# Transformer decoder layer: biased causal attention, gated feed-forward, two layer norms

A Trainium2 kernel in Tile, and a series of changes to it. Each change is traced through the code, then its result is given.

Weights stream from HBM into `raw` tiles, and ScalarE and VectorE split each one into a float32r part `hi` and a remainder `lo`, so that three matmuls per k-tile add up a near-fp32 product in a PSUM bank. The list `blocks` fixes the order of the matmul blocks for the sections `Q`, `WO`, `FU` and `DN`; `before` and `after` hang the evacuations, attention steps, layer norms and loads on numbered blocks. The relative bias is built once by a one-hot matmul, stored in the DRAM tile `rows`, and read back skewed by `load_bias` so that `at_s` can add it and the causal mask to the logits. All buffers are pool tiles, among them 36 slots of tag `p4`, 12 of `s2`, 16 of `tiny` and 8 PSUM banks. Semaphores come from the tracked reads and writes of these tiles, and a tile waits at its first write until a slot of its tag is free.

## The inputs

The reference program's inputs, by name, type and shape:

~~~text
x: float32 [1, 256, 2048]
rel_bias: float32 [32, 16]
moba_w_qkv: float32 [1, 2048, 6144]
moba_w_o: float32 [1, 2048, 2048]
swa_w_qkv: float32 [0, 2048, 2560]
swa_sinks: float32 [0, 16]
swa_w_o: float32 [0, 2048, 2048]
nsa_w_in: float32 [0, 2048, 5168]
nsa_cmp_pos: float32 [0, 2, 32, 128]
nsa_cmp_w1: float32 [0, 2, 4096, 256]
nsa_cmp_w2: float32 [0, 2, 256, 128]
nsa_w_o: float32 [0, 2048, 2048]
mla_w_down: float32 [0, 2048, 1088]
mla_q_norm: float32 [0, 512]
mla_kv_norm: float32 [0, 512]
mla_w_uq: float32 [0, 512, 3072]
mla_w_ukv: float32 [0, 512, 4096]
mla_w_o: float32 [0, 2048, 2048]
ln1_g: float32 [1, 2048]
ln1_b: float32 [1, 2048]
ffn_w_gate: float32 [1, 2048, 5632]
ffn_w_up: float32 [1, 2048, 5632]
ffn_w_down: float32 [1, 5632, 2048]
ln2_g: float32 [1, 2048]
ln2_b: float32 [1, 2048]
~~~

## The kernel

This version passes the check below.

~~~python
import math
from contextlib import ExitStack
import numpy as np
import concourse.bass as bass
import concourse.tile as tile
from concourse import mybir
from concourse._compat import with_exitstack
F = mybir.dt.float32
R = mybir.dt.float32r
AF = mybir.ActivationFunctionType
OP = mybir.AluOpType
P = 128
S = 256
D = 2048
H = 16
HD = 128
FF = 5632
NB = 32
MAXD = 128
ALPHA = 2.0 ** 0.25
EPS = 1e-5
CW = 512
BIG = -3.0e38
RL = 384
P4 = 36
RAW = 6
S2 = 12
SKEW_WO = 3
SKEW_F = 4
SKEW_D = 3
AHEAD = 3
WARM = 9
EARLY = {0: -1, 1: 0, 2: 1, 3: 2}
@with_exitstack
def decoder_layer(ctx: ExitStack, tc: tile.TileContext, x, xt, rel_bias, w_qkv, w_o, g1, b1, gb1,
                  w_gate, w_up, w_down, g2, b2, c_ident, c_hot, c_mask, out):
    nc = tc.nc
    const = ctx.enter_context(tc.tile_pool(name="const", bufs=1))
    sb = ctx.enter_context(tc.tile_pool(name="sb", bufs=1))
    ps = ctx.enter_context(tc.tile_pool(name="ps", bufs=8, space=bass.MemoryType.PSUM))
    dr = ctx.enter_context(tc.tile_pool(name="dr", bufs=1, space=bass.MemoryType.DRAM))
    ctx.enter_context(tc.manual_schedule())
    def p4(shape, dt, name):
        return sb.tile(shape, dt, tag="p4", bufs=P4, name=name)
    def s2(shape, dt, name):
        return sb.tile(shape, dt, tag="s2", bufs=S2, name=name)
    def tiny(shape, name):
        return sb.tile(shape, F, tag="tiny", bufs=16, name=name)
    def bank(name):
        return ps.tile([P, CW], F, tag="b", bufs=8, name=name)
    def f32(t):
        return t.bitcast(F)
    def split(hi, lo, src):
        nc.scalar.activation(hi, src, AF.Copy)
        nc.vector.tensor_tensor(lo, src, f32(hi), op=OP.subtract)
    class Sec:
        def __init__(self, name, chunks, npair, lhs):
            self.name, self.chunks, self.npair, self.lhs = name, chunks, npair, lhs
            self.acc = {}
            self.pieces = {}
            self.raws = {}
    xT = [tuple(p4([P, 4, S], R, f"x{n}{q}") for n in "hl") for q in range(4)]
    x_raw = {}
    def load_x(p, ks):
        if p not in x_raw:
            x_raw[p] = s2([P, 2, S], F, f"xr{p}")
        nc.sync.dma_start(x_raw[p][:, ks, :], xt[p][:, ks, :])
    def split_x(p, ks):
        hi, lo = xT[p // 2]
        a = 2 * (p % 2)
        split(hi[:, a + ks.start:a + ks.stop, :], lo[:, a + ks.start:a + ks.stop, :], x_raw[p][:, ks, :])
    ident = const.tile([P, P], F, name="ident")
    zero = const.tile([P, CW], mybir.dt.bfloat16, name="zero")
    nc.vector.memset(zero, 0.0)
    wb = bank("warm")
    for _ in range(WARM):
        nc.tensor.matmul(wb, zero[:, :P], zero, start=True, stop=True)
    hot = const.tile([NB, RL], F, name="hot")
    tab = const.tile([NB, H], F, name="tab")
    msk = const.tile([H, RL], F, name="msk")
    mhalf = const.tile([P, 1], F, name="mhalf")
    nc.gpsimd.memset(mhalf, -0.5)
    gbT = const.tile([P, 32], F, name="gbT")
    rows = dr.tile([H, RL], F, name="rows")
    bias_t = {}
    def load_small():
        for t, src in ((hot, c_hot), (tab, rel_bias), (msk, c_mask), (ident, c_ident), (gbT, gb1)):
            nc.sync.dma_start(t, src)
    def make_bias():
        pb = bank("pb")
        nc.tensor.matmul(pb[:H, :RL], tab, hot, start=True, stop=True)
        rs = const.tile([H, RL], F, name="rs")
        nc.vector.tensor_tensor(rs, pb[:H, :RL], msk, op=OP.add)
        nc.gpsimd.dma_start(rows, rs)
    def load_bias(g):
        t = sb.tile([P, 4, 2 * P], F, tag="bias", bufs=2, name=f"bias{g}")
        src = bass.AP(tensor=rows.tensor, offset=rows.offset + 4 * g * RL,
                      ap=[[1, P], [RL, 4], [1, 2 * P]])
        nc.gpsimd.dma_start(t, src)
        bias_t[g] = t
    def x_lhs(kt, m):
        hi, lo = xT[kt // 4]
        return hi[:, kt % 4, m * P:(m + 1) * P], lo[:, kt % 4, m * P:(m + 1) * P]
    oT = {}
    def o_lhs(kt, m):
        hi, lo = oT[kt // 4]
        return hi[:, kt % 4, m * P:(m + 1) * P], lo[:, kt % 4, m * P:(m + 1) * P]
    x1T = {}
    def x1_lhs(kt, m):
        hi, lo = x1T[m, kt // 8]
        return hi[:, kt % 8, :], lo[:, kt % 8, :]
    hS = {}
    def h_lhs(kt, m):
        hi, lo = hS[kt // 4]
        return hi[:, kt % 4, m * P:(m + 1) * P], lo[:, kt % 4, m * P:(m + 1) * P]
    Q = [Sec(f"q{g}", [(w_qkv, 4 * i + g) for i in range(3)], 8, x_lhs) for g in range(4)]
    WO = [Sec(f"o{i}", [(w_o, 2 * i + c) for c in range(2)], 8, o_lhs) for i in range(2)]
    NF = FF // CW
    FU = [Sec(f"f{i}", [(w_gate, i), (w_up, i)], 8, x1_lhs) for i in range(NF)]
    DN = Sec("d", [(w_down, c) for c in range(4)], FF // (2 * P), h_lhs)
    blocks, ticks = [], {}
    def add(sec, pairs, m, chunks=None, ks=(0, 1)):
        blocks.append((sec, pairs, m, range(len(sec.chunks)) if chunks is None else chunks, ks))
        return len(blocks) - 1
    def alternate(sec, a, b):
        for p in range(a, b):
            add(sec, [p], 0)
            add(sec, [p], 1)
    for k in range(2):
        for m in range(2):
            add(Q[0], [0], m, ks=[k])
    alternate(Q[0], 1, 8)
    for s in Q[1:]:
        alternate(s, 0, 8)
    alternate(WO[0], 0, 8)
    k = 8 - SKEW_WO
    alternate(WO[1], 0, k)
    wo_t = [[add(WO[1], list(range(k, 8)), m, [c]) for c in range(2)] for m in range(2)]
    f0_t = [[add(FU[0], [p], m) for p in range(SKEW_F)] for m in range(2)]
    alternate(FU[0], SKEW_F, 8)
    for s in FU[1:]:
        alternate(s, 0, 8)
    k = DN.npair - SKEW_D
    alternate(DN, 0, k)
    dn_p = list(range(k, DN.npair))
    dn_t = [[add(DN, dn_p, m, [c]) for c in range(4)] for m in range(2)]
    first, last = {}, {}
    for t, (s, pairs, m, *_) in enumerate(blocks):
        for p in pairs:
            first.setdefault((s.name, p), t)
        last[s.name, m] = t
    start = {k: t - AHEAD for k, t in first.items()}
    for p, t in EARLY.items():
        start["f0", p] = wo_t[0][0] + t
    order = sorted(((start[s.name, p], first[s.name, p], s, p) for s in [*Q, *WO, *FU, DN] for p in range(s.npair) if s is not Q[0] or p),
                   key=lambda v: (v[1], v[3]))
    def load_piece(s, p, c):
        w, col = s.chunks[c]
        r = sb.tile([P, 2, CW], F, tag="raw", bufs=RAW, name=f"r_{s.name}_{p}_{c}")
        src = w[p, col]
        if s is not Q[0] or p:
            nc.sync.dma_start(r, src)
        s.raws[p, c] = r, src
    def split_piece(s, p, c):
        if (p, c) not in s.raws:
            load_piece(s, p, c)
        r, _ = s.raws.pop((p, c))
        hi = p4([P, 2, CW], R, f"wh_{s.name}_{p}_{c}")
        lo = p4([P, 2, CW], R, f"wl_{s.name}_{p}_{c}")
        split(hi, lo, r)
        s.pieces[p, c] = (hi, lo)
    def block(s, pairs, m, chunks, ks):
        for c in chunks:
            if (m, c) not in s.acc:
                s.acc[m, c] = bank(f"acc_{s.name}_{m}_{c}")
        nk = 2 * s.npair
        for p in pairs:
            for k in ks:
                kt = 2 * p + k
                lh, ll = s.lhs(kt, m)
                for c in chunks:
                    hi, lo = s.pieces[p, c]
                    a = s.acc[m, c]
                    nc.tensor.matmul(a, lh, hi[:, k, :], start=kt == 0, stop=False)
                    nc.tensor.matmul(a, lh, lo[:, k, :], start=False, stop=False)
                for c in chunks:
                    hi, lo = s.pieces[p, c]
                    nc.tensor.matmul(s.acc[m, c], ll, hi[:, k, :], start=False, stop=kt == nk - 1)
    SC = HD ** -0.5
    grp = {}
    def qkv_evac(g, m):
        s = Q[g]
        if m == 0:
            grp[g] = (p4([P, 2, CW], F, f"qn{g}"), p4([P, 2, CW], F, f"kn{g}"),
                      p4([P, 2, CW], R, f"vh{g}"), p4([P, 2, CW], R, f"vl{g}"))
        qn, kn, vh, vl = grp[g]
        nc.scalar.activation(qn[:, m, :], s.acc[m, 0], AF.Copy, scale=SC)
        nc.vector.tensor_copy(kn[:, m, :], s.acc[m, 1])
        split(vh[:, m, :], vl[:, m, :], s.acc[m, 2])
    att = {}
    def at_t1(h):
        g, j = divmod(h, 4)
        qn, kn, _, _ = grp[g]
        b = bank("t1")
        for i, (t, m) in enumerate(((qn, 0), (qn, 1), (kn, 0), (kn, 1))):
            nc.tensor.transpose(out=b[:, i * P:(i + 1) * P], in_=t[:, m, j * P:(j + 1) * P], identity=ident)
        hi, lo = s2([P, CW], R, "qkh"), s2([P, CW], R, "qkl")
        split(hi, lo, b)
        att[h] = [hi, lo]
    def at_s(h):
        g, j = divmod(h, 4)
        hi, lo = att[h]
        b = bank("lg")
        for qs, o, n in ((slice(P, 2 * P), 0, 2 * P), (slice(0, P), 2 * P, P)):
            ks = slice(2 * P, 2 * P + n)
            for i, (a, c) in enumerate(((hi, hi), (hi, lo), (lo, hi))):
                nc.tensor.matmul(b[:, o:o + n], a[:, qs], c[:, ks], start=i == 0, stop=i == 2)
        sc = s2([P, 3 * P], F, "sc")
        mx = tiny([P, 2], "mx")
        bt = bias_t[g]
        nc.vector.tensor_tensor_reduce(out=sc[:, :2 * P], in0=b[:, :2 * P], in1=bt[:, j, ::-1], scale=1.0,
                                       scalar=BIG, op0=OP.add, op1=OP.max, accum_out=mx[:, 0:1])
        nc.vector.tensor_tensor_reduce(out=sc[:, 2 * P:], in0=b[:, 2 * P:3 * P], in1=bt[:, j, P - 1::-1], scale=1.0,
                                       scalar=BIG, op0=OP.add, op1=OP.max, accum_out=mx[:, 1:2])
        nm = tiny([P, 2], "nm")
        nc.vector.tensor_scalar(nm, mx, -1.0, None, op0=OP.mult)
        sm = tiny([P, 2], "sm")
        nc.scalar.activation(sc[:, :2 * P], sc[:, :2 * P], AF.Exp, bias=nm[:, 0:1], accum_out=sm[:, 0:1])
        nc.scalar.activation(sc[:, 2 * P:], sc[:, 2 * P:], AF.Exp, bias=nm[:, 1:2], accum_out=sm[:, 1:2])
        att[h] = [sc, sm]
    def at_n(h):
        sc, sm = att[h]
        rs = tiny([P, 2], "rs")
        nc.vector.tensor_scalar(rs, sm, 1e-30, None, op0=OP.max)
        nc.vector.reciprocal(rs, rs)
        nc.vector.tensor_scalar(sc[:, :2 * P], sc[:, :2 * P], rs[:, 0:1], None, op0=OP.mult)
        nc.vector.tensor_scalar(sc[:, 2 * P:], sc[:, 2 * P:], rs[:, 1:2], None, op0=OP.mult)
    def at_t2(h):
        sc, _ = att[h]
        b = bank("t2")
        for i, o in enumerate((2 * P, 0, P)):
            nc.tensor.transpose(out=b[:, i * P:(i + 1) * P], in_=sc[:, o:o + P], identity=ident)
        hi, lo = s2([P, 3 * P], R, "pth"), s2([P, 3 * P], R, "ptl")
        split(hi, lo, b[:, :3 * P])
        att[h] = [hi, lo]
    def at_o(h):
        g, j = divmod(h, 4)
        hi, lo = att.pop(h)
        _, _, vh, vl = grp[g]
        if j == 0:
            oT[g] = (p4([P, 4, S], R, f"oh{g}"), p4([P, 4, S], R, f"ol{g}"))
        b = bank("ov")
        js = slice(j * P, (j + 1) * P)
        n = 0
        for m, o, ks, w in ((0, 0, 0, 2 * P), (1, P, 2 * P, P)):
            for a, c in ((vh, hi), (vh, lo), (vl, hi)):
                nc.tensor.matmul(b[:, o:o + w], a[:, m, js], c[:, ks:ks + w], start=n == 0, stop=n == 5)
                n += 1
        oh, ol = oT[g]
        split(oh[:, j, :], ol[:, j, :], b[:, :S])
    def att_steps(g):
        steps = []
        for a in (4 * g, 4 * g + 2):
            b = a + 1
            one = [[(at_t1, a)], [(at_t1, b)], [(at_s, a)], [(at_s, b), (at_n, a)],
                   [(at_n, b), (at_t2, a)], [(at_t2, b)], [(at_o, a)], [(at_o, b)]]
            if g == 3:
                one = [one[0] + one[1], one[2], one[3], one[4][:1], one[4][1:], one[5], one[6] + one[7]]
            steps += one
        return steps
    y_t, ln = {}, {}
    def load_ln(gam, bet, name):
        ts = []
        for v in (gam, bet):
            pair = [p4([P, 1024], F, f"{name}{i}") for i in range(2)]
            for i, t in enumerate(pair):
                nc.sync.dma_start(t, bass.AP(tensor=v.tensor, offset=v.offset + i * 1024,
                                               ap=[[0, P], [1, 1024]]))
            ts.append(pair)
        ln["p"] = ts
    def reload_x():
        for m in range(2):
            for h in range(2):
                t = p4([P, 1024], F, f"y{m}{h}")
                nc.sync.dma_start(t, x[m * P:(m + 1) * P, h * 1024:(h + 1) * 1024])
                y_t[m, h] = t
    def ych(m, c):
        return y_t[m, c // 2][:, (c % 2) * CW:(c % 2 + 1) * CW]
    def pch(i, c):
        return ln["p"][i][c // 2][:, (c % 2) * CW:(c % 2 + 1) * CW]
    def residual(acc, m, c):
        if c == 0:
            ln["st", m] = sb.tile([P, 4, 6], F, tag="st", bufs=2, name="st")
        nc.vector.scalar_tensor_tensor(ych(m, c), ych(m, c), ALPHA, acc, op0=OP.mult, op1=OP.add)
        nc.vector.bn_stats(ln["st", m][:, c, :], ych(m, c))
    def ln_stats(m):
        mv = tiny([P, 2], "mv")
        nc.vector.bn_aggr(mv, ln["st", m])
        ve = tiny([P, 1], "ve")
        nc.vector.tensor_scalar(ve, mv[:, 1:2], EPS, None, op0=OP.add)
        rstd = tiny([P, 1], "rstd")
        nc.gpsimd.tensor_tensor(rstd, ve, mhalf, op=OP.pow)
        ln["mv", m], ln["r", m] = mv, rstd
    def ln_scale(m, c):
        y = ych(m, c)
        nc.vector.tensor_scalar(y, y, ln["mv", m][:, 0:1], ln["r", m], op0=OP.subtract, op1=OP.mult)
    def ln1_t(m, c):
        if c % 2 == 0:
            x1T[m, c // 2] = (p4([P, 8, P], R, "x1h"), p4([P, 8, P], R, "x1l"))
        src = ych(m, c)
        b = bank("tr")
        t = s2([P, CW], F, "x1f")
        for j in range(4):
            js = slice(j * P, (j + 1) * P)
            nc.tensor.transpose(out=b[:, js], in_=src[:, js], identity=ident)
        for j in range(4):
            js = slice(j * P, (j + 1) * P)
            k = 4 * c + j
            g, s = gbT[:, k:k + 1], gbT[:, 16 + k:17 + k]
            if j < 3:
                nc.scalar.activation(t[:, js], b[:, js], AF.Identity, scale=g, bias=s)
            else:
                nc.vector.tensor_scalar(t[:, js], b[:, js], g, s, op0=OP.mult, op1=OP.add)
        hi, lo = x1T[m, c // 2]
        a = 4 * (c % 2)
        split(hi[:, a:a + 4, :], lo[:, a:a + 4, :], t.rearrange("p (j c) -> p j c", j=4))
    def ln1_affine(m, c):
        y = ych(m, c)
        nc.vector.tensor_tensor(y, y, pch(0, c), op=OP.mult)
        nc.vector.tensor_tensor(y, y, pch(1, c), op=OP.add)
    def ln2_a(m, c):
        y = ych(m, c)
        nc.vector.scalar_tensor_tensor(y, y, ln["mv", m][:, 0:1], pch(0, c), op0=OP.subtract, op1=OP.mult)
    def ln2_b(m, c, eng):
        y = ych(m, c)
        if eng is nc.vector:
            eng.scalar_tensor_tensor(y, y, ln["r", m], pch(1, c), op0=OP.mult, op1=OP.add)
        else:
            nc.scalar.activation(y, y, AF.Identity, scale=ln["r", m])
            eng.tensor_tensor(y, y, pch(1, c), op=OP.add)
        nc.sync.dma_start(out[m * P:(m + 1) * P, c * CW:(c + 1) * CW], y)
    hn, hT = {}, {}
    def gate_evac(i, m):
        s = FU[i]
        sg = s2([P, CW], F, "sg")
        nc.scalar.activation(sg, s.acc[m, 0], AF.Silu)
        t = s2([P, CW], F, "hn")
        nc.vector.tensor_tensor(t, s.acc[m, 1], sg, op=OP.mult)
        hn[i, m] = t
    def gate_t(i, m):
        if m == 0:
            hT[i] = p4([P, 4, S], F, f"hT{i}")
        b = bank("ht")
        t = hn.pop((i, m))
        for j in range(4):
            nc.tensor.transpose(out=b[:, j * P:(j + 1) * P], in_=t[:, j * P:(j + 1) * P], identity=ident)
        nc.scalar.activation(hT[i][:, :, m * P:(m + 1) * P], b.rearrange("p (j c) -> p j c", j=4), AF.Copy)
    def split_h(i):
        t = hT.pop(i)
        hi, lo = p4([P, 4, S], R, f"hh{i}"), p4([P, 4, S], R, f"hl{i}")
        split(hi, lo, t)
        hS[i] = (hi, lo)
    pre, post = {}, {}
    def before(t, f, *a):
        pre.setdefault(t, []).append((f, a))
    def after(t, f, *a):
        post.setdefault(t, []).append((f, a))
    after(6, load_small)
    after(9, make_bias)
    for g in range(4):
        after(10 if g < 2 else last[f"q{g - 1}", 1], load_bias, g)
        for m in range(2):
            after(last[f"q{g}", m], qkv_evac, g, m)
        t0 = last[f"q{g}", 1] + 1
        for n, step in enumerate(att_steps(g)):
            for f, h in step:
                after(t0 + n, f, h)
    after(last["o0", 0] - 6, reload_x)
    for m in range(2):
        for c in range(2):
            after(last["o0", m], lambda m=m, c=c: residual(WO[0].acc[m, c], m, c))
    def res1(m, c):
        residual(WO[1].acc[m, c], m, 2 + c)
    for m in range(2):
        for c in range(2):
            after(wo_t[m][c], res1, m, c)
        after(wo_t[m][1], ln_stats, m)
        for c in range(4):
            after(wo_t[m][1], ln_scale, m, c)
    for m, at in ((0, [wo_t[1][0], wo_t[1][0], wo_t[1][1], f0_t[0][0]]),
                  (1, [f0_t[0][2], f0_t[0][2], f0_t[0][3], f0_t[1][0]])):
        for c in range(4):
            after(at[c], ln1_t, m, c)
    after(first["f1", 0], load_ln, g1, b1, "ln1")
    for m in range(2):
        for c in range(4):
            after(first["f1", 0] + 8 + 2 * (4 * m + c), ln1_affine, m, c)
    for i in range(NF):
        for m in range(2):
            t = last[f"f{i}", m]
            after(t, gate_evac, i, m)
            after(min(t + 2, first["d", 0]), gate_t, i, m)
    after(dn_t[0][0] - 12, load_ln, g2, b2, "ln2")
    for i in range(NF):
        t = first["d", 2 * i]
        before(t - 3 if i else t - 1, split_h, i)
    for m in range(2):
        for c, t in enumerate(dn_t[m]):
            after(t, lambda m=m, c=c: residual(DN.acc[m, c], m, c))
        after(t, ln_stats, m)
        V, G = nc.vector, nc.gpsimd
        if m == 0:
            for c in range(4):
                after(t, ln2_a, m, c)
                after(t, ln2_b, m, c, V)
        else:
            for c, eng in ((0, None), (1, None), (0, V), (1, G), (3, None), (2, None), (2, V), (3, G)):
                after(t, ln2_a, m, c) if eng is None else after(t, ln2_b, m, c, eng)
    s = Q[0]
    for c in range(3):
        load_piece(s, 0, c)
        s.pieces[0, c] = (p4([P, 2, CW], R, f"wh_first{c}"), p4([P, 2, CW], R, f"wl_first{c}"))
    for k in range(2):
        load_x(0, slice(k, k + 1))
        for c in range(3):
            r, src = s.raws[0, c]
            nc.sync.dma_start(r[:, k, :], src[:, k, :])
    for k in range(2):
        split_x(0, slice(k, k + 1))
        for c in range(3):
            hi, lo = s.pieces[0, c]
            split(hi[:, k, :], lo[:, k, :], s.raws[0, c][0][:, k, :])
    n = 0
    for t, blk in enumerate(blocks):
        for f, a in pre.get(t, []):
            f(*a)
        while n < len(order) and order[n][0] <= t:
            _, _, ss, p = order[n]
            if ss is Q[0]:
                load_x(p, slice(0, 2))
                split_x(p, slice(0, 2))
            for c in range(len(ss.chunks)):
                split_piece(ss, p, c)
            n += 1
        block(*blk)
        for f, a in post.get(t, []):
            f(*a)
def _constants():
    n = np.arange(2 * P)
    half = NB // 2
    nf = np.maximum(n, half).astype(np.float32)
    large = half + (np.log(nf / np.float32(half)) / math.log(MAXD / half) * (NB - half)).astype(np.int32)
    bucket = np.where(n < half, n, np.minimum(large, NB - 1))
    hot = np.zeros((NB, RL), np.float32)
    mask = np.zeros((H, RL), np.float32)
    for u in range(RL):
        if P - 1 <= u < 3 * P - 1:
            hot[bucket[u - P + 1], u] = 1.0
        else:
            mask[:, u] = BIG
    return np.eye(P, dtype=np.float32), hot, mask
def kernel(**inputs):
    import concourse.bacc as bacc
    from concourse.bass_utils import run_bass_kernel_spmd
    ident, hot, mask = _constants()
    def tiles(w, k, n):
        return w.reshape(k // (2 * P), 2, P, n // CW, CW).transpose(0, 3, 2, 1, 4)
    x = inputs["x"].reshape(S, D)
    given = {
        "x": x, "xt": x.reshape(S, D // (2 * P), 2, P).transpose(1, 3, 2, 0),
        "rel_bias": inputs["rel_bias"],
        "w_qkv": tiles(inputs["moba_w_qkv"], D, 3 * D), "w_o": tiles(inputs["moba_w_o"], D, D),
        "g1": inputs["ln1_g"].reshape(D), "b1": inputs["ln1_b"].reshape(D),
        "gb1": np.concatenate([inputs[n].reshape(D // P, P) for n in ("ln1_g", "ln1_b")]).transpose(1, 0),
        "w_gate": tiles(inputs["ffn_w_gate"], D, FF), "w_up": tiles(inputs["ffn_w_up"], D, FF),
        "w_down": tiles(inputs["ffn_w_down"], FF, D),
        "g2": inputs["ln2_g"].reshape(D), "b2": inputs["ln2_b"].reshape(D),
        "c_ident": ident, "c_hot": hot, "c_mask": mask,
    }
    nc = bacc.Bacc("TRN2", target_bir_lowering=False, num_devices=1)
    arrays, args = {}, []
    for name, a in given.items():
        a = np.ascontiguousarray(a)
        arrays[f"in_{name}"] = a
        args.append(nc.dram_tensor(f"in_{name}", a.shape, mybir.dt.from_np(a.dtype), kind="ExternalInput").ap())
    out = nc.dram_tensor("out_0", (S, D), F, kind="ExternalOutput").ap()
    with tile.TileContext(nc) as tc:
        decoder_layer(tc, *args, out)
    r = run_bass_kernel_spmd(nc, [arrays], core_ids=[0])
    return r.results[0]["out_0"].reshape(1, S, D)
~~~

## The check

Each version is built for the chip and then run in the instruction-level simulator with its race detector on. The run must end, and the outputs must be finite and agree with the reference within bounds. A version can fail by a data race (a PSUM bank conflict among them), a semaphore race, a deadlock, NaN or inf, wrong values, a read of memory that it has not written, or a refusal by the build. The simulator fills memory that was never written with NaN and refuses most reads of bytes that still belong to an earlier tile. Tile gives a tile its slot at its first write; tiles of one tag take their slots in the order in which the code first writes them, while other ready work may be reordered; a deadlock over slots is found when the kernel is built.

## Change 1, to the kernel above

~~~diff
--- before.py
+++ after.py
@@ -81,7 +81,7 @@
     mhalf = const.tile([P, 1], F, name="mhalf")
     nc.gpsimd.memset(mhalf, -0.5)
     gbT = const.tile([P, 32], F, name="gbT")
-    rows = dr.tile([H, RL], F, name="rows")
+    rows = dr.tile([P, H, RL], F, name="rows")
     bias_t = {}
     def load_small():
         for t, src in ((hot, c_hot), (tab, rel_bias), (msk, c_mask), (ident, c_ident), (gbT, gb1)):
@@ -91,11 +91,12 @@
         nc.tensor.matmul(pb[:H, :RL], tab, hot, start=True, stop=True)
         rs = const.tile([H, RL], F, name="rs")
         nc.vector.tensor_tensor(rs, pb[:H, :RL], msk, op=OP.add)
-        nc.gpsimd.dma_start(rows, rs)
+        nc.gpsimd.dma_start(rows.rearrange("p h u -> h p u"),
+                            rs.rearrange("h (o u) -> h o u", o=1).broadcast_to([H, P, RL]))
     def load_bias(g):
         t = sb.tile([P, 4, 2 * P], F, tag="bias", bufs=2, name=f"bias{g}")
-        src = bass.AP(tensor=rows.tensor, offset=rows.offset + 4 * g * RL,
-                      ap=[[1, P], [RL, 4], [1, 2 * P]])
+        src = bass.AP(tensor=rows.tensor, offset=rows.offset + 4 * g * RL + P - 1,
+                      ap=[[H * RL - 1, P], [RL, 4], [1, 2 * P]])
         nc.gpsimd.dma_start(t, src)
         bias_t[g] = t
     def x_lhs(kt, m):
@@ -218,9 +219,9 @@
         sc = s2([P, 3 * P], F, "sc")
         mx = tiny([P, 2], "mx")
         bt = bias_t[g]
-        nc.vector.tensor_tensor_reduce(out=sc[:, :2 * P], in0=b[:, :2 * P], in1=bt[:, j, ::-1], scale=1.0,
+        nc.vector.tensor_tensor_reduce(out=sc[:, :2 * P], in0=b[:, :2 * P], in1=bt[:, j, :], scale=1.0,
                                        scalar=BIG, op0=OP.add, op1=OP.max, accum_out=mx[:, 0:1])
-        nc.vector.tensor_tensor_reduce(out=sc[:, 2 * P:], in0=b[:, 2 * P:3 * P], in1=bt[:, j, P - 1::-1], scale=1.0,
+        nc.vector.tensor_tensor_reduce(out=sc[:, 2 * P:], in0=b[:, 2 * P:3 * P], in1=bt[:, j, P:], scale=1.0,
                                        scalar=BIG, op0=OP.add, op1=OP.max, accum_out=mx[:, 1:2])
         nm = tiny([P, 2], "nm")
         nc.vector.tensor_scalar(nm, mx, -1.0, None, op0=OP.mult)
@@ -297,7 +298,7 @@
         mv = tiny([P, 2], "mv")
         nc.vector.bn_aggr(mv, ln["st", m])
         ve = tiny([P, 1], "ve")
-        nc.vector.tensor_scalar(ve, mv[:, 1:2], EPS, None, op0=OP.add)
+        nc.gpsimd.tensor_scalar(ve, mv[:, 1:2], EPS, None, op0=OP.add)
         rstd = tiny([P, 1], "rstd")
         nc.gpsimd.tensor_tensor(rstd, ve, mhalf, op=OP.pow)
         ln["mv", m], ln["r", m] = mv, rstd
@@ -454,8 +455,8 @@
     hot = np.zeros((NB, RL), np.float32)
     mask = np.zeros((H, RL), np.float32)
     for u in range(RL):
-        if P - 1 <= u < 3 * P - 1:
-            hot[bucket[u - P + 1], u] = 1.0
+        if u < 2 * P:
+            hot[bucket[2 * P - 1 - u], u] = 1.0
         else:
             mask[:, u] = BIG
     return np.eye(P, dtype=np.float32), hot, mask
~~~

The change stores a copy of the bias rows per partition in `rows`, reverses the table in `_constants`, skews the read in `load_bias`, drops the reversed reads in `at_s`, and moves the `ve` add to GpSimd. Two things are to be checked: whether each column of `bt` holds the bias for its query-key distance, and whether the broadcast write fills every element of `rows` that `load_bias` reads.

`_constants` sets `hot[bucket[2 * P - 1 - u], u] = 1.0` for `u < 2 * P`, so column u holds the bias of distance 255 - u, and columns 256 to 383 hold `BIG`. `load_bias` starts at `P - 1` and steps `H * RL - 1`, so partition p reads copy p at column 127 - p + c, between 0 and 382, inside one row of 384. Column c of `bt` thus carries 128 + p - c. The first reduce pairs key k with c = k and needs 128 + p - k; the second pairs it with c = 128 + k and needs p - k. Both agree, and a negative distance lands in a `BIG` column.

The write names each of the 128 x 16 x 384 elements of `rows` once. Only its source repeats, which the DMA page of the Trainium skill permits. Every `load_bias` reads the tile `rows`, so Tile makes it wait for that write to complete.

The moved add reads `mv` from SBUF, which GpSimd can reach, and is ordered by the tracked accesses to `mv` and `ve`.

Verdict: it passes the check.

Result: the version passed the check.

## Change 2, on top of change 1

~~~diff
--- before.py
+++ after.py
@@ -108,8 +108,8 @@
         return hi[:, kt % 4, m * P:(m + 1) * P], lo[:, kt % 4, m * P:(m + 1) * P]
     x1T = {}
     def x1_lhs(kt, m):
-        hi, lo = x1T[m, kt // 8]
-        return hi[:, kt % 8, :], lo[:, kt % 8, :]
+        hi, lo = x1T[kt // 4]
+        return hi[:, kt % 4, m * P:(m + 1) * P], lo[:, kt % 4, m * P:(m + 1) * P]
     hS = {}
     def h_lhs(kt, m):
         hi, lo = hS[kt // 4]
@@ -140,7 +140,9 @@
     f0_t = [[add(FU[0], [p], m) for p in range(SKEW_F)] for m in range(2)]
     alternate(FU[0], SKEW_F, 8)
     for s in FU[1:]:
-        alternate(s, 0, 8)
+        for p in range(8):
+            for k in range(2):
+                add(s, [p], None, ks=[k])
     k = DN.npair - SKEW_D
     alternate(DN, 0, k)
     dn_p = list(range(k, DN.npair))
@@ -170,7 +172,28 @@
         lo = p4([P, 2, CW], R, f"wl_{s.name}_{p}_{c}")
         split(hi, lo, r)
         s.pieces[p, c] = (hi, lo)
+    def block_t(s, pairs, chunks, ks):
+        nk = 2 * s.npair
+        for c in chunks:
+            for h in range(2):
+                if (c, h) not in s.acc:
+                    s.acc[c, h] = bank(f"acc_{s.name}_{c}_{h}")
+        for p in pairs:
+            for k in ks:
+                kt = 2 * p + k
+                xh, xl = x1T[kt // 4]
+                xh, xl = xh[:, kt % 4, :], xl[:, kt % 4, :]
+                for c in chunks:
+                    hi, lo = s.pieces[p, c]
+                    for j in range(4):
+                        a = s.acc[c, j // 2][:, (j % 2) * S:(j % 2 + 1) * S]
+                        js = slice(j * P, (j + 1) * P)
+                        nc.tensor.matmul(a, hi[:, k, js], xh, start=kt == 0 and j % 2 == 0, stop=False)
+                        nc.tensor.matmul(a, hi[:, k, js], xl, start=False, stop=False)
+                        nc.tensor.matmul(a, lo[:, k, js], xh, start=False, stop=kt == nk - 1 and j % 2 == 1)
     def block(s, pairs, m, chunks, ks):
+        if m is None:
+            return block_t(s, pairs, chunks, ks)
         for c in chunks:
             if (m, c) not in s.acc:
                 s.acc[m, c] = bank(f"acc_{s.name}_{m}_{c}")
@@ -306,8 +329,8 @@
         y = ych(m, c)
         nc.vector.tensor_scalar(y, y, ln["mv", m][:, 0:1], ln["r", m], op0=OP.subtract, op1=OP.mult)
     def ln1_t(m, c):
-        if c % 2 == 0:
-            x1T[m, c // 2] = (p4([P, 8, P], R, "x1h"), p4([P, 8, P], R, "x1l"))
+        if m == 0:
+            x1T[c] = (p4([P, 4, S], R, "x1h"), p4([P, 4, S], R, "x1l"))
         src = ych(m, c)
         b = bank("tr")
         t = s2([P, CW], F, "x1f")
@@ -322,9 +345,9 @@
                 nc.scalar.activation(t[:, js], b[:, js], AF.Identity, scale=g, bias=s)
             else:
                 nc.vector.tensor_scalar(t[:, js], b[:, js], g, s, op0=OP.mult, op1=OP.add)
-        hi, lo = x1T[m, c // 2]
-        a = 4 * (c % 2)
-        split(hi[:, a:a + 4, :], lo[:, a:a + 4, :], t.rearrange("p (j c) -> p j c", j=4))
+        hi, lo = x1T[c]
+        ms = slice(m * P, (m + 1) * P)
+        split(hi[:, :, ms], lo[:, :, ms], t.rearrange("p (j c) -> p j c", j=4))
     def ln1_affine(m, c):
         y = ych(m, c)
         nc.vector.tensor_tensor(y, y, pch(0, c), op=OP.mult)
@@ -356,6 +379,14 @@
         for j in range(4):
             nc.tensor.transpose(out=b[:, j * P:(j + 1) * P], in_=t[:, j * P:(j + 1) * P], identity=ident)
         nc.scalar.activation(hT[i][:, :, m * P:(m + 1) * P], b.rearrange("p (j c) -> p j c", j=4), AF.Copy)
+    def gate_direct(i):
+        s = FU[i]
+        hT[i] = p4([P, 4, S], F, f"hT{i}")
+        for h in range(2):
+            sg = s2([P, CW], F, "sg")
+            nc.scalar.activation(sg, s.acc[0, h], AF.Silu)
+            nc.vector.tensor_tensor(hT[i][:, 2 * h:2 * h + 2, :], s.acc[1, h].rearrange("p (j c) -> p j c", j=2),
+                                    sg.rearrange("p (j c) -> p j c", j=2), op=OP.mult)
     def split_h(i):
         t = hT.pop(i)
         hi, lo = p4([P, 4, S], R, f"hh{i}"), p4([P, 4, S], R, f"hl{i}")
@@ -396,11 +427,11 @@
     for m in range(2):
         for c in range(4):
             after(first["f1", 0] + 8 + 2 * (4 * m + c), ln1_affine, m, c)
-    for i in range(NF):
-        for m in range(2):
-            t = last[f"f{i}", m]
-            after(t, gate_evac, i, m)
-            after(min(t + 2, first["d", 0]), gate_t, i, m)
+    for m in range(2):
+        after(last["f0", m], gate_evac, 0, m)
+        after(last["f0", m] + 2, gate_t, 0, m)
+    for i in range(1, NF):
+        after(last[f"f{i}", None], gate_direct, i)
     after(dn_t[0][0] - 12, load_ln, g2, b2, "ln2")
     for i in range(NF):
         t = first["d", 2 * i]
~~~

The change computes the gate and up products of all FFN sections but the first in transposed form, re-keys `x1T` by four k-tiles over both token halves, and forms `hT` in `gate_direct`. Two things are to be checked: whether both halves of each bank in `block_t` begin from cleared written-bits, and whether the `p4` slots suffice, in first-write order, for the `x1T` and `hT` tiles.

In `block_t` a bank holds two halves: even j in columns 0 to 255, odd j in 256 to 511. At kt 0 the even `hi` by `xh` matmul comes first, with start set and 128 output partitions. The PSUM page of the Trainium skill states that this clears the bits of the whole bank over the quadrants written, and that matmuls complete in program order. The odd half's first matmul therefore overwrites, and all later ones add. `gate_direct` puts bank h into slices 2h and 2h + 1 of `hT[i]`, matching j.

`x1T` is eight tiles of 4 KiB per partition. After `wo_t[1][0]` its first four join 4 `y_t`, 4 `oT`, 6 `WO[1]` and 16 `FU[0]` tiles: 34 of 36. In `FU[10]`, 4 `y_t`, 8 `x1T`, 12 weight and 10 `hT` tiles make 34. The `DN` pieces, eight per pair, do run out of slots, but those they await are freed by `split_h` or by matmul blocks, and all that these read was written before the waiting piece. No wait closes a circle.

Verdict: it passes the check.

Result: the version passed the check.

## Change 3, on top of change 1

~~~diff
--- before.py
+++ after.py
@@ -219,9 +219,9 @@
         sc = s2([P, 3 * P], F, "sc")
         mx = tiny([P, 2], "mx")
         bt = bias_t[g]
-        nc.vector.tensor_tensor_reduce(out=sc[:, :2 * P], in0=b[:, :2 * P], in1=bt[:, j, :], scale=1.0,
+        nc.vector.tensor_tensor_reduce(out=sc[:, :2 * P], in0=b[:, :2 * P], in1=bt[:, j, ::-1], scale=1.0,
                                        scalar=BIG, op0=OP.add, op1=OP.max, accum_out=mx[:, 0:1])
-        nc.vector.tensor_tensor_reduce(out=sc[:, 2 * P:], in0=b[:, 2 * P:3 * P], in1=bt[:, j, P:], scale=1.0,
+        nc.vector.tensor_tensor_reduce(out=sc[:, 2 * P:], in0=b[:, 2 * P:3 * P], in1=bt[:, j, P - 1::-1], scale=1.0,
                                        scalar=BIG, op0=OP.add, op1=OP.max, accum_out=mx[:, 1:2])
         nm = tiny([P, 2], "nm")
         nc.vector.tensor_scalar(nm, mx, -1.0, None, op0=OP.mult)
~~~

The change makes the two `tensor_tensor_reduce` calls in `at_s` read `bt` with its columns reversed, leaving `load_bias` and `_constants` as they are. Two things are to be checked: whether the `bt` column paired with each key holds the bias for that query-key distance, and whether the `BIG` entries from `c_mask` fall on exactly the keys that follow the query.

`load_bias` gives `bt` at partition p, column c the element in column 127 - p + c of its row, and `_constants` puts distance 255 - u in column u. Column c therefore holds distance 128 + p - c. The first reduce serves query 128 + p and needs 128 + p - k for key k. With `::-1`, key k meets c = 255 - k, which holds p + k - 127; the two agree only if 2k = 255, so for no key. The second serves query p and needs p - k. With `P - 1::-1`, key k meets c = 127 - k, which holds 1 + p + k, larger than p - k for every key.

`BIG` fills columns 256 and above. The second reduce touches column 254 - p - k, never above 254, so nothing is masked: query 0 should see key 0 alone, yet attends to all 128 keys. The first touches column 382 - p - k, which is masked only when p + k is at most 126; those keys precede the query, while the keys that follow it stay open. The attention is wrong from query 0 on.

Verdict: it gives wrong values.

Result: the version gave wrong values.

~~~text
output 0 (1, 256, 2048): relative error 1.270e-01 (under 2e-2 is asked for); farthest at (0, 0, 371): -3.7599685192108154 for 3.4101905822753906
~~~

## Change 4, to the kernel above

~~~diff
--- before.py
+++ after.py
@@ -218,9 +218,9 @@
         sc = s2([P, 3 * P], F, "sc")
         mx = tiny([P, 2], "mx")
         bt = bias_t[g]
-        nc.vector.tensor_tensor_reduce(out=sc[:, :2 * P], in0=b[:, :2 * P], in1=bt[:, j, ::-1], scale=1.0,
+        nc.vector.tensor_tensor_reduce(out=sc[:, :2 * P], in0=b[:, :2 * P], in1=bt[:, j, :], scale=1.0,
                                        scalar=BIG, op0=OP.add, op1=OP.max, accum_out=mx[:, 0:1])
-        nc.vector.tensor_tensor_reduce(out=sc[:, 2 * P:], in0=b[:, 2 * P:3 * P], in1=bt[:, j, P - 1::-1], scale=1.0,
+        nc.vector.tensor_tensor_reduce(out=sc[:, 2 * P:], in0=b[:, 2 * P:3 * P], in1=bt[:, j, P:], scale=1.0,
                                        scalar=BIG, op0=OP.add, op1=OP.max, accum_out=mx[:, 1:2])
         nm = tiny([P, 2], "nm")
         nc.vector.tensor_scalar(nm, mx, -1.0, None, op0=OP.mult)
~~~

The change makes the two `tensor_tensor_reduce` calls in `at_s` read `bt` in forward column order, with the second starting at column P, leaving `load_bias` and `_constants` as they are. Two things are to be checked: whether the `BIG` entries from `c_mask` meet exactly the keys that follow the query, and whether each `bt` column read holds the bias for its query-key distance.

In `_constants`, columns 0 to 126 and column 383 of a row hold `BIG`, and any other column u holds the bias of distance u - 127. `load_bias` uses `ap=[[1, P], [RL, 4], [1, 2 * P]]`, so partition p, column c of `bt` is column p + c of the row. The second reduce serves queries 0 to 127 and reads c = 128 + k, that is column 128 + p + k, between 128 and 382. No `BIG` lies there, so query 0 attends to all 128 keys where only key 0 is allowed. The first reduce serves query 128 + p and reads column p + k, masked when p + k is at most 126. Those keys all precede the query, and the keys after it stay open.

The distances miss as well. The first reduce finds p + k - 127 where 128 + p - k is needed, equal only if 2k = 255, so never. The second finds p + k + 1 where p - k is needed, always too large. Mask and bias are both misplaced, so the attention output is wrong in every row from query 0 on.

Verdict: it gives wrong values.

Result: the version gave wrong values.

~~~text
output 0 (1, 256, 2048): relative error 1.270e-01 (under 2e-2 is asked for); farthest at (0, 0, 371): -3.7599685192108154 for 3.410191297531128
~~~

## Change 5, on top of change 1

~~~diff
--- before.py
+++ after.py
@@ -455,8 +455,8 @@
     hot = np.zeros((NB, RL), np.float32)
     mask = np.zeros((H, RL), np.float32)
     for u in range(RL):
-        if u < 2 * P:
-            hot[bucket[2 * P - 1 - u], u] = 1.0
+        if P - 1 <= u < 3 * P - 1:
+            hot[bucket[u - P + 1], u] = 1.0
         else:
             mask[:, u] = BIG
     return np.eye(P, dtype=np.float32), hot, mask
~~~

The change rebuilds `hot` and `mask` in `_constants` with distances ascending from column P - 1 and masked columns on either side, leaving `load_bias` and `at_s` as they are. Two things are to be checked: whether the column of `rows` that reaches each query-key pair carries the bucket of that pair's distance, and whether the `BIG` columns reach exactly the keys that follow the query.

With the new lines, column u of a row holds the bias of distance u - 127 for u from 127 to 382, and `BIG` fills columns 0 to 126 and column 383. `load_bias` still starts at `P - 1` and steps `H * RL - 1`, so partition p, column c of `bt` is column 127 - p + c and carries distance c - p. The first reduce, for query 128 + p, reads c = k and gets k - p where 128 + p - k is needed; they agree only at k = p + 64. The second, for query p, reads c = 128 + k and gets 128 + k - p where p - k is needed; they agree only at k = p - 64.

In the second reduce the column is 255 - p + k, between 128 and 382, so no `BIG` is met: query 0 attends to all 128 keys instead of key 0 alone. In the first the column is 127 - p + k, masked when k < p. Those keys precede the query, while keys beyond 128 + p stay open. The mask is off from query 0 on, so the values are wrong.

Verdict: it gives wrong values.

Result: the version gave wrong values.

~~~text
output 0 (1, 256, 2048): relative error 1.253e-01 (under 2e-2 is asked for); farthest at (0, 0, 371): -3.5579254627227783 for 3.4101905822753906
~~~
